# A change to a kernel

A Trainium2 kernel in Tile. Each change is traced through the code before it is run; then its result is given, and at the end why.

## The inputs

From the reference program:

~~~python
D_MODEL = 1024
BATCH = 1
SEQ = 1024
DEPTH = 2
DEC_BATCH = 1
DEC_SEQ = 64
PAST_LEN = 256
CHUNK = 64
N_MIXERS = 2
N_ATTN = (DEPTH + 1) // 2
N_HGRN = DEPTH // 2
N_HEADS = 16
N_KV = 4
HEAD_DIM = 64
GROUP = N_HEADS // N_KV
ROT_DIM = HEAD_DIM // 4
ROPE_THETA = 500000.0
WINDOW = 128
WIN_CHUNKS = WINDOW // CHUNK
Q_DIM = N_HEADS * HEAD_DIM
KV_DIM = N_KV * HEAD_DIM
HG_EXPAND = 128
HG_HEADS = D_MODEL // HG_EXPAND
HG_DK = HG_EXPAND
HG_DV = D_MODEL // HG_HEADS
HG_F = HG_HEADS * HG_DK
D_FF = 4 * D_MODEL
EPS = 1e-5
kernel_name = "hybrid_swa_sink_hgrn2_stream_step"
_drawn_inputs = setup_inputs
def setup_inputs(seed: int = 0) -> dict:
    key = jax.random.key(seed)
    ks = jax.random.split(key, 20)
    f32 = jnp.float32
    def nrm(k, shape, scale):
        return jax.random.normal(k, shape, f32) * scale
    cache_rows = min(WINDOW, PAST_LEN)
    return {
        "x_prompt": nrm(ks[0], (BATCH, SEQ, D_MODEL), 1.0),
        "x_sample": nrm(ks[1], (DEC_BATCH, DEC_SEQ, D_MODEL), 1.0),
        "cache_k": nrm(ks[2], (N_ATTN, DEC_BATCH, cache_rows, N_KV, HEAD_DIM), 1.0),
        "cache_v": nrm(ks[3], (N_ATTN, DEC_BATCH, cache_rows, N_KV, HEAD_DIM), 1.0),
        "state_s": nrm(ks[4], (N_HGRN, DEC_BATCH, HG_HEADS, HG_DK, HG_DV), 0.5),
        "mixer_norm": 1.0 + nrm(ks[5], (DEPTH, D_MODEL), 0.01),
        "mlp_norm": 1.0 + nrm(ks[6], (DEPTH, D_MODEL), 0.01),
        "attn_w_qkv": nrm(ks[7], (N_ATTN, D_MODEL, Q_DIM + 2 * KV_DIM), D_MODEL ** -0.5),
        "attn_w_o": nrm(ks[8], (N_ATTN, Q_DIM, D_MODEL), Q_DIM ** -0.5),
        "attn_sinks": nrm(ks[9], (N_ATTN, N_HEADS), 0.5),
        "hgrn_w_in": nrm(ks[10], (N_HGRN, D_MODEL, 2 * HG_F + 2 * D_MODEL), D_MODEL ** -0.5),
        "hgrn_lb": nrm(ks[11], (N_HGRN, HG_F), 1.0),
        "hgrn_out_norm": 1.0 + nrm(ks[12], (N_HGRN, HG_DV), 0.01),
        "hgrn_w_o": nrm(ks[13], (N_HGRN, D_MODEL, D_MODEL), D_MODEL ** -0.5),
        "mlp_w_up": nrm(ks[14], (DEPTH, D_MODEL, D_FF), D_MODEL ** -0.5),
        "mlp_w_down": nrm(ks[15], (DEPTH, D_FF, D_MODEL), D_FF ** -0.5),
        "final_norm": 1.0 + nrm(ks[16], (D_MODEL,), 0.01),
    }
def setup_inputs(seed=0):
    import zlib
    import numpy as np
    out = dict(_drawn_inputs(seed))
    spreads = {}
    factors = {'state_s': 7.595,
     'mixer_norm': 5.296,
     'mlp_norm': 4.599,
     'attn_sinks': 8.0,
     'hgrn_out_norm': 8.0,
     'final_norm': 5.687}
    for name, (base, spread) in spreads.items():
        noise = np.random.default_rng([zlib.crc32(name.encode()), seed]).standard_normal(out[name].shape)
        drawn = base * np.exp(spread * noise) if base else spread * noise
        out[name] = __import__('jax').numpy.asarray(drawn.astype(out[name].dtype))
    for name, factor in factors.items():
        out[name] = (out[name] * factor).astype(out[name].dtype)
    return out
~~~

## The kernel

This version passes the check below. Parts that the changes do not touch are left out, as marked.

~~~python
import math
from contextlib import ExitStack
import concourse.bass as bass
import concourse.tile as tile
from concourse import mybir
from concourse.masks import make_identity
F32 = mybir.dt.float32
F32R = mybir.dt.float32r
U8 = mybir.dt.uint8
BF16 = mybir.dt.bfloat16
AF = mybir.ActivationFunctionType
ALU = mybir.AluOpType
AX = mybir.AxisListType
PSUM = bass.MemoryType.PSUM
P = 128
D = 1024
KT = D // P
TP = 1024
TS = 64
T = TP + TS
CH64 = ((0, 384), (384, 384), (768, 320))
CH3 = ((0, 364), (364, 362), (726, 362))
CHF = ((0, 416), (416, 416), (832, 256))
CH4 = ((0, 272), (272, 272), (544, 272), (816, 272))
TH = T // 2
GROUPS = (4, 8, 6, 8, 6)
NH = 16
NKV = 4
HD = 64
NF = 32
EPS = 1e-5
NLEV = 5
NA = 6
NB = 6
class Trunk:
    def __init__(self, ctx, tc, A, O):
        self.ctx, self.tc, self.nc, self.A, self.O = ctx, tc, tc.nc, A, O
        nc = self.nc
        self.cp = ctx.enter_context(tc.tile_pool(name="const", bufs=1))
        self.wp = ctx.enter_context(tc.tile_pool(name="weights", bufs=2))
# ... lines 41 to 43 left out
        self.xp = [None] * 4
        self.xh = [cp.tile([P, T], F32R, name=f"xh{k}") for k in range(KT)]
        self.xl = [cp.tile([P, T], F32R, name=f"xl{k}") for k in range(KT)]
        self.ident = cp.tile([P, P], F32, name="ident")
        self.ones = cp.tile([P, P], F32, name="ones")
        self.eps = cp.tile([P, 1], F32, name="eps")
        self.gains = cp.tile([P, 5, KT], F32, name="gains")
        nc.sync.dma_start(self.gains[:], A["gains"])
    def new_norm(self):
        self.due = {0, 1, 2}
        self.ss = self.rstd = self.cp.tile([P, T], F32, name="ss", tag="ss")
    def pair(self, p, dt=F32):
        return self.cp.tile([P, 2, T], dt, name=f"pair{p}", tag=f"pair{p}")
    def x(self, k):
        return self.xp[k // 2][:, k % 2, :]
    def consts(self):
        nc = self.nc
        make_identity(nc, self.ident[:])
        nc.vector.memset(self.ones[:], 1.0)
        nc.vector.memset(self.eps[:], EPS)
    def weight(self, src, n=8, into=None):
        w = []
        into = into or self.wtiles()
        for a in range(0, n, 4):
            b = min(4, n - a)
            raw = self.raw()
            self.queue.dma_start(raw[:, :b, :], src[:, a:a + b, :])
            w += self.parts(raw[:, :b, :], [t[:, a:a + b, :] for t in into])
        return w
    def raw(self):
        return self.wp.tile([P, 4, P], F32, name="raw", tag="raw", bufs=3)
    def wtiles(self):
        self.half = None
        return [self.wp.tile([P, 8, P], F32R, name=f"w{t}", tag=f"w{t}", bufs=2) for t in ("hi", "lo")]
    def parts(self, raw, into=None):
        nc = self.nc
        n = raw.shape[1]
        if into is None:
            if self.half:
                ts, a, self.half = self.half, 4, None
            else:
                ts, a = self.wtiles(), 0
                self.half = ts
            into = [t[:, a:a + n, :] for t in ts]
        hi, lo = into
        nc.scalar.copy(hi, raw)
        nc.vector.tensor_sub(lo, raw, hi.bitcast(F32))
        return [(hi[:, k, :], lo[:, k, :]) for k in range(n)]
    def product(self, w, ins, c, ps=None):
        nc = self.nc
        s, n = self.CH[c]
        ps = ps or self.bank()
        last = len(ins) - 1
        for i, ((wh, wl), (ih, il)) in enumerate(zip(w, ins)):
            nc.tensor.matmul(ps[:, :n], wh, ih[:, s:s + n], start=i == 0, stop=False)
            nc.tensor.matmul(ps[:, :n], wh, il[:, s:s + n], start=False, stop=False)
            nc.tensor.matmul(ps[:, :n], wl, ih[:, s:s + n], start=False, stop=i == last)
        return ps[:, :n], s, n
    def scaled(self, c, bank=None):
        if c in self.due:
            self.due.remove(c)
            self.norm_scale(c, bank([P, 512]) if bank else self.bank())
    def banks(self, ctx, name, n):
        self.mm = ctx.enter_context(self.tc.tile_pool(name=name, bufs=n, space=PSUM))
    def bank(self):
        return self.mm.tile([P, 512], F32, name="mm", tag="mm")
    def xin(self):
        return [(self.xh[k], self.xl[k]) for k in range(KT)]
    def scale_part(self, gi, k, c):
        nc = self.nc
        s, n = self.CH[c]
        x = self.x(k)[:, s:s + n]
        g = self.gains[:, gi, k:k + 1]
        nc.scalar.activation(self.xh[k][:, s:s + n], x, AF.Copy, scale=g)
        nc.vector.scalar_tensor_tensor(self.xl[k][:, s:s + n], x, g, self.xh[k][:, s:s + n].bitcast(F32),
                                       ALU.mult, ALU.subtract)
    def square_part(self, k, c, sq=None, engine=None):
        nc = self.nc
        s, n = self.CH[c]
        x = self.x(k)[:, s:s + n]
        if k == 0:
            nc.scalar.activation(self.ss[:, s:s + n], x, AF.Square)
        else:
            sq = sq or self.small(n, k % 2)
            nc.scalar.activation(sq[:, :n], x, AF.Square)
            return (engine or nc.vector).tensor_add(self.ss[:, s:s + n], self.ss[:, s:s + n], sq[:, :n])
    def small(self, n, i):
        if n <= 8:
            return self.wp.tile([P, 8], F32, name="s", tag=f"s{i}", bufs=1)
        if n <= 384:
            return self.wp.tile([P, 384], F32, name="n", tag=f"n{i}", bufs=1)
        return self.big.tile([P, 512], F32, name="m", tag=f"m{i}", bufs=1)
    def inv_root(self, out, ps, n, dim):
        nc = self.nc
        v, y = self.small(n, 0), self.small(n, 1)
        nc.scalar.activation(out, ps, AF.Ln, bias=self.eps[:, 0:1], scale=1.0 / dim)
        nc.vector.tensor_scalar(v[:, :n], ps, 1.0 / dim, EPS, ALU.mult, ALU.add)
        nc.scalar.activation(out, out, AF.Exp, scale=-0.5)
        nc.scalar.activation(y[:, :n], out, AF.Square)
        nc.vector.tensor_mul(y[:, :n], y[:, :n], v[:, :n])
        nc.vector.tensor_scalar(y[:, :n], y[:, :n], -0.5, 1.5, ALU.mult, ALU.add)
        nc.vector.tensor_mul(out, out, y[:, :n])
    def norm_scale(self, c, ps):
        nc = self.nc
        s, n = self.CH[c]
        nc.tensor.matmul(ps[:, :n], self.ones[:], self.ss[:, s:s + n], start=True, stop=True)
        self.inv_root(self.rstd[:, s:s + n], ps[:, :n], n, D)
    def split(self, k, c):
        nc = self.nc
        s, n = self.CH[c]
        nc.scalar.copy(self.xh[k][:, s:s + n], self.x(k)[:, s:s + n])
        nc.vector.tensor_sub(self.xl[k][:, s:s + n], self.x(k)[:, s:s + n], self.xh[k][:, s:s + n].bitcast(F32))
    def attention(self):
        nc, tc, A, O = self.nc, self.tc, self.A, self.O
        with ExitStack() as ctx:
            ap = ctx.enter_context(tc.tile_pool(name="attn", bufs=1))
            self.CH = CH64
            self.banks(ctx, "mmA", 3)
            psA = ctx.enter_context(tc.tile_pool(name="psA", bufs=1, space=PSUM))
# ... lines 163 to 172 left out
            vt = ap.tile([P, 2, T], F32, name="vt", tag="qs", bufs=2)
            ps = []
            for c in range(3):
                for k in range(KT):
                    self.scale_part(0, k, c)
                for t in range(2):
                    b = psA.tile([P, 512], F32, name="v", tag=("sc", "pt")[c - 1], bufs=2) if c else None
                    ps.append(self.product(wv[t], self.xin(), c, b)[0])
            for c in range(3):
                for k in range(KT):
                    self.square_part(k, c, k and ap.tile([P, 384], F32, name="sq", tag=f"t{k % 2}", bufs=3))
# ... lines 184 to 187 left out
            sink = ap.tile([P, 8], F32, name="sink")
            nsink = ap.tile([P, 8], F32, name="nsink")
# ... lines 190 to 197 left out
            vtok = ap.tile([P, 10, 256], F32, name="vtok")
            nc.vector.memset(vtok[0:64, 9, :], 0.0)
            nc.sync.dma_start(vtok[:, 8, :], A["cache_v"])
            ptts = self.cp.tile([P, T], F32, name="ptts", tag="ss")
            ptts = [ptts[:, 384 * u:384 * u + 384].rearrange("p (n t) -> p n t", t=P) for u in range(2)]
            pbuf = [ap.tile([P, 2, 384], F32, name=f"p{i}") for i in range(2)]
            vone = [ap.tile([P, 2, 64], F32, name=f"vone{i}") for i in range(3)]
            for t in pbuf + vone:
                nc.gpsimd.memset(t[:], 0.0)
            def values(t):
                nc.sync.dma_start(O["v"][t], vt[:, t, TP - 128:T])
                for b in range(0, 9, 4):
                    pt = psA.tile([P, 4, P], F32, name="pt", tag="pt", bufs=2)
                    if b < 8:
                        for i in range(4):
                            nc.tensor.transpose(pt[:, i, :], vt[:, t, (b + i) * P:(b + i + 1) * P], self.ident[:])
                        nc.scalar.copy(vtok[:, b:b + 4, t * P:(t + 1) * P], pt[:])
                    else:
                        nc.tensor.transpose(pt[:, 0, :], vt[:, t, T - P:T], self.ident[:])
                        nc.scalar.copy(vtok[64:, 9, t * P:(t + 1) * P], pt[64:, 0, :])
            kd = [ap.tile([P, 1216], F32, name=f"kd{g}") for g in range(NKV)]
            for g in range(NKV):
                nc.sync.dma_start(kd[g][:, T:], A["cache_k"][g])
            def rope(pa, pb, place):
                wa, wb = self.weight(A["w_qkv"][pa]), self.weight(A["w_qkv"][pb])
                for c in range(3):
                    ps, s, n = self.product(wa, self.xin(), c)
                    t0 = ap.tile([P, 384], F32, name="t0", tag="t0", bufs=3)[:, :n]
                    t1 = ap.tile([P, 384], F32, name="t1", tag="t1", bufs=3)[:, :n]
# ... lines 227 to 230 left out
                    for half, (u, tab_, op) in enumerate(((t0, sr, ALU.subtract), (t1, cr, ALU.add))):
                        t2 = ap.tile([P, 384], F32, name="t2", tag="t2", bufs=2)[:, :n]
# ... lines 233 to 235 left out
                    yield
            def place_k(half, u, s, n):
                for j in range(NKV):
                    src = u[32 * j:32 * j + 32, :]
                    for r in (32 * half, 64 + 32 * half):
                        (nc.gpsimd if r < 64 else nc.sync).dma_start(kd[j][r:r + 32, s:s + n], src)
                if s + n == T:
                    nc.sync.dma_start(O["k"][half], u[:, TP - 128 - s:n])
# ... lines 244 to 246 left out
            def q_group(g, qs):
                qs.append(ap.tile([P, 17, 2, 64], F32, name="qs", tag="qs", bufs=2))
                def place_q(half, u, s, n):
                    for j in range(4):
                        src = u[32 * j:32 * j + 32, :].rearrange("p (c t) -> p c t", t=64)
                        r = 64 * (j // 2) + 32 * half
                        dst = qs[0][r:r + 32, s // 64:(s + n) // 64, j % 2, :]
                        (nc.gpsimd if g == 0 and r >= 64 else nc.sync).dma_start(dst, src)
                yield from rope(4 + 2 * g, 5 + 2 * g, place_q)
            def heads(g, qs):
                o = self.xp[g] = self.pair(g)
                def scores(m):
# ... lines 259 to 265 left out
                    nmax = ap.tile([P, 2, 2], F32, name="nmax", tag="nmax", bufs=3)
                    den = ap.tile([P, 2, 2], F32, name="den", tag="den", bufs=3)
                    es = ap.tile([P, 2, 2], F32, name="es", tag="es", bufs=3)
                    ps = [psA.tile([P, 2, 256], F32, name="sc", tag="sc", bufs=2) for u in range(2)]
# ... lines 270 to 299 left out
                def values_(m, cs, ni, nu, den, pb):
                    kts = range(0 if 0 < m < 8 else 1, 3)
                    for u in range(2):
                        pt = psA.tile([P, 4, P], F32, name="pt", tag="pt", bufs=2)
# ... lines 304 to 306 left out
                    po = psA.tile([P, 2, 2, 128], F32, name="po", tag="po")
                    dv = slice(g * 64, g * 64 + 64)
                    for u in range(2):
                        def term(kt, out, v, start, stop):
                            nc.tensor.matmul(out, ptts[u][:, kt, :], v, start=start, stop=stop)
# ... lines 312 to 321 left out
                    ob = ap.tile([P, 4, 64], F32, name="ob", tag="ob")
# ... lines 323 to 325 left out
                    pq = psA.tile([P, 4, 128], F32, name="pq", tag="po")
# ... lines 327 to 339 left out
            def drain(g):
                for _ in g:
                    pass
            def mixed(main, fill, num):
                acc = 0.0
                for _ in main:
                    acc += num
                    while acc >= 1.0:
                        acc -= 1.0
                        next(fill, None)
                drain(fill)
# ... lines 351 to 357 left out
            self.queue = nc.sync
    def mix_out(self, wa, res, na):
        nc = self.nc
        def take(p):
            for k in (2 * p, 2 * p + 1):
                for c in range(3):
                    self.split(k, c)
            self.xp[p] = self.pair(p)
            nc.sync.dma_start(self.xp[p][:], res[:, 2 * p:2 * p + 2, :])
# ... lines 367 to 374 left out
        take(3)
    def mix_acc(self, w, ins, d, c):
        ps, s, n = self.product(w, ins, c)
        self.nc.vector.tensor_add(self.x(d)[:, s:s + n], self.x(d)[:, s:s + n], ps)
    def mix_rest(self, wa, wb, op, na):
        self.new_norm()
        ins = self.xin()
        def squares(k):
            for c in range(len(self.CH)):
                self.square_part(k, c)
        self.CH = CH64
        for d in range(6):
            if d >= na:
                w = self.weight(wa[d])
            elif d % 4 == 0:
                w = self.weight(wb[:, 2 * d:min(2 * na, 2 * d + 8), :], min(8, 2 * (na - d)))
            for c in range(3):
                if d < na:
                    self.mix_acc(w[2 * (d % 4):2 * (d % 4) + 2], ins[6:], d, c)
                else:
                    self.mix_acc(w, ins, d, c)
            squares(d)
            if d % 2:
                op.b11(d // 2)
                op.t24(d // 2)
        ws = [self.weight(wa[d]) for d in (6, 7)]
        self.CH = CH4
        for c in range(4):
            for d in (6, 7):
                self.mix_acc(ws[d - 6], ins, d, c)
        for j in range(2):
            for d in (6, 7):
                for c in (2 * j, 2 * j + 1):
                    self.square_part(d, c)
            if j == 0:
                for p in range(3):
                    op.b12(p)
                op.b11(3)
                op.b12(3)
        for p in range(3):
            op.t3(p)
    def recurrence(self):
        nc, tc, A, O = self.nc, self.tc, self.A, self.O
        with ExitStack() as ctx:
            hp = ctx.enter_context(tc.tile_pool(name="hgrn", bufs=1))
            self.CH = CH64
            self.banks(ctx, "mmB", 3)
            pb = ctx.enter_context(tc.tile_pool(name="psB", bufs=4, space=PSUM))
            def bank(shape):
                return pb.tile(shape, F32, name="pb", tag="pb")
            lb = hp.tile([P, 8], F32, name="lb")
            om = hp.tile([P, 8], F32, name="om")
            on = hp.tile([P, 1], F32, name="on")
            masks = hp.tile([P, 512], U8, name="masks")
            reset = hp.tile([P, T], BF16, name="reset")
            mf = hp.tile([P, 512], F32, name="mf", tag="tmp", bufs=2)
# ... lines 431 to 444 left out
            sct = [hp.tile([P, 9, P], F32, name=f"sct{i}") for i in range(1)]
            for t in sct:
                nc.gpsimd.memset(t[:], 0.0)
            for p in range(4):
                nc.sync.dma_start(self.xd[:, 2 * p:2 * p + 2, :], self.xp[p][:])
                self.xp[p] = None
            def sig(out, z, sign):
                nc.scalar.activation(out, z, AF.Exp, scale=-sign)
                nc.scalar.activation(out, out, AF.Ln, bias=1.0)
                nc.scalar.activation(out, out, AF.Exp, scale=-1.0)
            def proj(piece):
                w = self.weight(A["w_in"][piece])
                z = hp.tile([P, T], F32, name="z", tag="z", bufs=3)
# ... lines 458 to 467 left out
            def tmp():
                return hp.tile([P, T], F32, name="tmp", tag="tmp", bufs=2)
            def gates(h):
                r = {}
                z = proj(8 + h)
                r["f"] = f = hp.tile([P, T], F32, name="f", tag="f")
                bk = self.pair(3) if h % 2 else hp.tile([P, 2, T], F32, name="bk", tag="bk")
# ... lines 475 to 484 left out
                r["q"] = q = hp.tile([P, 9, 192], F32, name="q", tag="q", bufs=2)
# ... lines 486 to 494 left out
                r["v"] = v = hp.tile([P, 9, P], F32, name="v", tag="v", bufs=2)
                for b0 in range(0, 9, 4):
                    pt = pb.tile([P, 4, P], F32, name="pv", tag="pv", bufs=1)
# ... lines 498 to 505 left out
            def gate(h):
                z = proj(24 + h)
                t = tmp()
                sig(t[:], z[:], 1.0)
                nc.vector.scalar_tensor_tensor(z[:], z[:], on[:, 0:1], t[:], ALU.mult, ALU.mult)
                return z
            def mix(h, r):
# ... lines 513 to 567 left out
                eb = hp.tile([P, 17], F32, name="eb", tag="eb", bufs=2)
# ... lines 569 to 590 left out
                kt = hp.tile([P, 9, P], F32, name="kt", tag="kt", bufs=1)
# ... lines 592 to 600 left out
                st = hp.tile([P, 11, P], F32, name="st", tag="st", bufs=1)
# ... lines 602 to 618 left out
            def tail(h, sc, v, q, st, g):
                p = h // 2
                if h % 2 == 0:
                    self.xp[p] = self.pair(p) if h < 6 else hp.tile([P, 2, T], F32, name="o", tag="bk")
                ov = self.x(h)
                for b0 in range(0, 9, 3):
                    po = bank([P, 3, P])
                    q2 = hp.tile([P, 3], F32, name="hss", tag="hss", bufs=2)
# ... lines 627 to 629 left out
                    for i in range(3):
# ... lines 631 to 637 left out
                        sq = self.wp.tile([P, 384], F32, name="hsq", tag="n1", bufs=1)[:, :P]
                        nc.scalar.activation(sq[r_, :], po[r_, i, :], AF.Square, accum_out=q2[r_, i:i + 1])
                    rs = hp.tile([P, 3], F32, name="hrs", tag="hrs", bufs=2)
                    self.inv_root(rs[:], q2[:], 3, P)
                    on_ = self.wp.tile([P, 384], F32, name="hon", tag="n0", bufs=1).rearrange("p (n t) -> p n t", t=P)
# ... lines 643 to 658 left out
    def operands(self, gi, ep, up):
        nc = self.nc
        eh, el = ([ep.tile([P, T], F32R, name=f"e{t}{i}", tag=f"e{t}{i}") for i in range(6)] for t in "hl")
        B = {}
        for p in range(4):
            B["b11", p] = eh[p], el[p], 0
            B["t2", p] = eh[p], el[p], 1
            B["t4", p] = eh[4 + p // 2], el[4 + p // 2], p % 2
            B["t3", p] = self.xh[p], self.xl[p], 0
            B["b21", p] = self.xh[p], self.xl[p], 1
            B["t1", p] = B["b12", p] = self.xh[4 + p], self.xl[4 + p], 0
            B["b22", p] = self.xh[4 + p], self.xl[4 + p], 1
        B = {k: (h[:, TH * i:TH * i + TH], l[:, TH * i:TH * i + TH]) for k, (h, l, i) in B.items()}
        d1 = [None] * 4
        def tt():
            return up.tile([P, TH], F32, name="tt", tag="tt", bufs=3)[:]
        def quarter(p, i, j):
            return self.xp[p][:, i, TH * j:TH * j + TH], self.gains[:, gi, 2 * p + i:2 * p + i + 1]
        def scaled(dst, x, g):
            hi, lo = dst
            nc.scalar.activation(hi, x, AF.Copy, scale=g)
            nc.vector.scalar_tensor_tensor(lo, x, g, hi.bitcast(F32), ALU.mult, ALU.subtract)
        def split(dst, x):
            hi, lo = dst
            nc.scalar.copy(hi, x)
            nc.vector.tensor_sub(lo, x, hi.bitcast(F32))
        class Ops:
            def __getitem__(_, k):
                return B[k]
            def b11(_, p):
                scaled(B["b11", p], *quarter(p, 0, 0))
            def b12(_, p):
                scaled(B["b12", p], *quarter(p, 0, 1))
            def odd(_, p):
                scaled(B["b21", p], *quarter(p, 1, 0))
                scaled(B["b22", p], *quarter(p, 1, 1))
            def t1(_, p):
                scaled(B["t1", p], d1[p], quarter(p, 0, 0)[1])
            def t24(_, p):
                (x21, gb), (x22, _b), ga = quarter(p, 1, 0), quarter(p, 1, 1), quarter(p, 0, 0)[1]
                d1[p] = up.tile([P, TH], F32, name="d1", tag="d1", bufs=4)[:]
                nc.vector.tensor_sub(d1[p], quarter(p, 0, 1)[0], quarter(p, 0, 0)[0])
                g22, t2, t4 = tt(), tt(), tt()
                nc.scalar.activation(g22, x22, AF.Copy, scale=gb)
                nc.vector.scalar_tensor_tensor(t2, d1[p], ga, g22, ALU.mult, ALU.subtract)
                split(B["t2", p], t2)
                nc.vector.scalar_tensor_tensor(t4, x21, gb, t2, ALU.mult, ALU.add)
                split(B["t4", p], t4)
            def t3(_, p):
                (x12, ga), (x22, gb) = quarter(p, 0, 1), quarter(p, 1, 1)
                g22, t3 = tt(), tt()
                nc.scalar.activation(g22, x22, AF.Copy, scale=gb)
                nc.vector.scalar_tensor_tensor(t3, x12, ga, g22, ALU.mult, ALU.subtract)
                split(B["t3", p], t3)
        return Ops()
    def up(self, ctx, layer, op, up):
        nc = self.nc
        pu = ctx.enter_context(self.tc.tile_pool(name=f"pu{layer}", bufs=4, space=PSUM))
        def acc():
            return pu.tile([P, 2, 512], F32, name="pu", tag="pu")[:, :, :TH // 2]
        def cols(t):
            return t.rearrange("p (c n) -> p c n", c=2)
        turn, work = {}, []
        def room(name):
            i = turn[name] = turn.get(name, -1) + 1
            if name == "y":
                return work[i // 4 % 2][:, i % 4, :]
            j = 2 * ("s1", "s2", "s3", "c").index(name) + i % 2
            return work[2 + j // 4][:, j % 4, :]
        def norm(j, ps):
            out = self.rstd[:, TH * j:TH * j + TH]
            for c in range(2):
                nc.tensor.matmul(ps[:, c, :], self.ones[:], cols(out)[:, c, :], start=True, stop=True)
            v, y = (up.tile([P, TH], F32, name="tt", tag="tt", bufs=3)[:] for i in range(2))
            nc.vector.tensor_scalar(cols(v), ps, 1.0 / D, EPS, ALU.mult, ALU.add)
            nc.scalar.activation(out, v, AF.Ln)
            nc.scalar.activation(out, out, AF.Exp, scale=-0.5)
            nc.scalar.activation(y, out, AF.Square)
            nc.vector.tensor_mul(y, y, v)
            nc.vector.tensor_scalar(y, y, -0.5, 1.5, ALU.mult, ALU.add)
            nc.vector.tensor_mul(out, out, y)
        def whole(t, ps, i):
            w = self.parts(raw(t, i, self.wp))
            for p in range(4):
                for j in range(2):
                    for c in range(2):
                        for n, (x, y) in enumerate(((0, 0), (0, 1), (1, 0))):
                            nc.tensor.matmul(ps[j][:, c, :], w[p][x], cols(op[f"b{i + 1}{j + 1}", p][y])[:, c, :],
                                             start=i == p == n == 0, stop=i == 1 and p == 3 and n == 2)
        def raw(t, i, pool):
            r = self.raw() if pool is self.wp else pool.tile([P, 4, P], F32, name="raw", tag="raw", bufs=2)
            nc.sync.dma_start(r[:], self.A["w_up"][layer, t, i])
            return r[:]
        def mul(ps, w, name, more=False):
            for p in range(4):
                (wh, wl), (ih, il) = w[p], op[name, p]
                for c in range(2):
                    for i, (a, b) in enumerate(((wh, ih), (wh, il), (wl, ih))):
                        nc.tensor.matmul(ps[:, c, :], a, cols(b)[:, c, :], start=not more and p == i == 0,
                                         stop=p == 3 and i == 2, skip_group_check=True)
        def finish(t, j, a):
            y = room("y")
            r = self.rstd[:, TH * j:TH * j + TH]
            nc.vector.scalar_tensor_tensor(cols(y), a, 0.0, cols(r), ALU.max, ALU.mult)
            nc.scalar.activation(y, y, AF.Square)
            nc.gpsimd.dma_start(self.yk[layer][t, :, TH * j:TH * j + TH], y)
        def plus(name, ps, b):
            t = cols(room(name))
            nc.vector.tensor_tensor(t, ps, b, ALU.add)
            return t
        pn = [acc(), acc()]
        ps = [acc(), acc()]
        whole(0, ps, 0)
        self.half = None
# ... lines 773 to 777 left out
        ps = [ps, [acc(), acc()]]
# ... lines 779 to 784 left out
        for p in range(4):
            nc.sync.dma_start(self.xk[layer][:, 2 * p:2 * p + 2, :], self.xp[p][:])
        work += [self.pair(p).rearrange("p a (b n) -> p (a b) n", b=2) for p in range(4)]
        self.xp = [None] * 4
        for t in range(2):
            for j in range(2):
                finish(t, j, ps[t][j])
        def diff(tag, n, f, a, b):
            if tag == "q":
                t = up.tile([P, 4, P], F32, name=tag, tag=tag, bufs=n)[:]
            else:
                t = up.tile([P, TH], F32, name=tag, tag=tag, bufs=n)[:, :4 * P].rearrange("p (k n) -> p k n", k=4)
            f(t, a, b)
            return t
        add, sub = nc.vector.tensor_add, nc.vector.tensor_sub
        for m in range(1, NF // 2):
            ta, tb = 2 * m, 2 * m + 1
            a11 = raw(ta, 0, self.wp)
            b1, b2, b3, b4 = (acc() for i in range(4))
# ... lines 804 to 812 left out
            mul(b3, self.parts(q3), "t3")
            s3 = plus("s3", b3, s2)
            mul(b4, self.parts(q1), "t1")
            finish(tb, 1, plus("c", b4, s3))
            a12 = raw(ta, 1, up)
            mul(b1, self.parts(a12), "b21", True)
            finish(ta, 0, b1)
            mul(b3, self.parts(a22), "t4", True)
            finish(tb, 0, plus("c", b3, s2))
            q4 = diff("tt", 3, add, a12, q2)
            mul(b4, self.parts(q4), "b22", True)
            finish(ta, 1, plus("c", b4, s2))
    def down(self, ctx, layer, final, ep):
        nc, tc, A = self.nc, self.tc, self.A
        self.banks(ctx, f"pd{layer}", 8)
        hp = ctx.enter_context(tc.tile_pool(name=f"down{layer}", bufs=1))
        self.CH = CH3
        def hidden(t, hh, hl):
            y = hl[:].bitcast(F32)
            nc.gpsimd.dma_start(y, self.yk[layer][t])
            nc.scalar.copy(hh[:], y)
            nc.vector.tensor_sub(hl[:], y, hh[:].bitcast(F32))
            return hh, hl
        def normed(c, ks):
            s, n = self.CH[c]
            for k in ks:
                y = hp.tile([P, 416], F32, name="y", tag="y", bufs=4)
                nc.vector.scalar_tensor_tensor(y[:, :n], self.x(k)[:, s:s + n], self.gains[:, 4, k:k + 1],
                                               self.rstd[:, s:s + n], ALU.mult, ALU.mult)
                nc.sync.dma_start(self.O["y"][:, k, s:s + n], y[:, :n])
        k0 = 0
        for g, n in enumerate(GROUPS):
            last = g == len(GROUPS) - 1
            hs = []
            for i in range(n):
                if g % 2:
                    h = self.xh[i], self.xl[i]
                else:
                    h = (ep.tile([P, T], F32R, name=f"e{t}{i}", tag=f"e{t}{i}") for t in "hl")
                hs.append(hidden(k0 + i, *h))
            if not g:
                self.xp = [self.pair(p) for p in range(4)]
                for p in range(4):
                    nc.sync.dma_start(self.xp[p][:], self.xk[layer][:, 2 * p:2 * p + 2, :])
            if last:
                self.new_norm()
            def part(d, into=None):
                return self.weight(A["w_down"][layer, d, :, k0:k0 + n, :], n, into)
            if last and final:
                self.CH, self.big = CHF, hp
                order = (6, 7, 0, 1, 2, 3, 4, 5)
                ws = {d: part(d, [t[i][:, :n * P].rearrange("p (n t) -> p n t", t=P) for t in (self.xh, self.xl)])
                      for d, i in zip(range(KT), order)}
                for c in range(3):
                    for d in range(KT):
                        self.mix_acc(ws[d], hs, d, c)
                        done = self.square_part(d, c)
                        if c and d == 2:
                            self.scaled(c - 1)
                            normed(c - 1, (range(KT), range(3))[c - 1])
                self.scaled(2)
                with tc.issue_after(done.ins):
                    normed(1, range(3, KT))
                    normed(2, range(KT))
                return
            for d in range(KT):
                w = part(d)
                for c in range(3):
                    self.mix_acc(w, hs, d, c)
                if last:
                    for c in range(3):
                        self.scale_part(2, d, c)
                        if d:
                            self.square_part(d - 1, c)
            k0 += n
        for c in range(3):
            self.square_part(KT - 1, c)
    def mlp(self, layer, wa, wb, na, final):
        tc = self.tc
        with ExitStack() as ctx:
            ep = ctx.enter_context(tc.tile_pool(name=f"mlp{layer}", bufs=1))
            with ExitStack() as c2:
                up = c2.enter_context(tc.tile_pool(name=f"up{layer}", bufs=1))
                with ExitStack() as c3:
                    self.banks(c3, f"mr{layer}", 8)
                    op = self.operands(1 + 2 * layer, ep, up)
                    self.mix_rest(wa, wb, op, na)
                with ExitStack() as c3:
                    self.up(c3, layer, op, up)
            with ExitStack() as c2:
                self.down(c2, layer, final, ep)
    def run(self):
        A = self.A
        self.attention()
        self.mlp(0, A["w_oa"], A["w_ob"], NA, False)
        self.recurrence()
        self.mlp(1, A["hw_oa"], A["hw_ob"], NB, True)
_PERM = list(range(0, 8)) + list(range(16, 40)) + list(range(8, 16)) + list(range(40, 64))
def _masks():
    import numpy as np
    m = np.zeros((P, 512), np.float32)
    s = np.arange(P)
    for lev in range(NLEV + 1):
        h = 32 >> lev
        for c in range(64):
            seg = c // h
            m[:, lev * 64 + c] = (s // (2 * h) == seg) & (s % (2 * h) < h)
    m[:, 384:] = np.eye(P)
    return m
def _rope():
    import numpy as np
    pos = np.concatenate([np.arange(TP), 256 + np.arange(TS)]).astype(np.float32)
    inv = (500000.0 ** (-(np.arange(8, dtype=np.float64) * 2.0) / 16.0)).astype(np.float32)
    ang = (pos[:, None] * inv[None, :]).astype(np.float32).astype(np.float64)
    c = np.ones((32, T), np.float32)
    s = np.zeros((32, T), np.float32)
    c[:8] = np.cos(ang).T
    s[:8] = np.sin(ang).T
    return np.stack([np.tile(c, (4, 1)), np.tile(s, (4, 1))], axis=1)
def _pieces(w, cols):
    import numpy as np
    w = w[:, cols]
    k, n = w.shape
    return np.ascontiguousarray(w.reshape(k // P, P, n // P, P).transpose(2, 1, 0, 3))
def _wo(w, na):
    import numpy as np
    p = w.reshape(KT, P, KT, P).transpose(2, 1, 0, 3)
    b = p[:na, :, 6:, :].transpose(1, 0, 2, 3).reshape(P, 2 * na, P)
    return np.ascontiguousarray(p), np.ascontiguousarray(b)
def layout(i):
# ... lines 943 to 947 left out
    for part in (0, 1):
        cols += [1024 + 64 * j + d for j in range(NKV) for d in _PERM[32 * part:32 * part + 32]]
    for g in range(NKV):
        for part in (0, 1):
# ... lines 952 to 958 left out
    a["hw_oa"], a["hw_ob"] = _wo(i["hgrn_w_o"][0], NB)
    a["w_in"] = _pieces(i["hgrn_w_in"][0], slice(None))
    a["w_up"] = i["mlp_w_up"].reshape(2, 4, 2, P, NF, P).transpose(0, 4, 2, 3, 1, 5)
    a["w_down"] = i["mlp_w_down"].reshape(2, NF, P, KT, P).transpose(0, 3, 2, 1, 4)
    a["gains"] = np.stack([i["mixer_norm"][0], i["mlp_norm"][0], i["mixer_norm"][1], i["mlp_norm"][1],
                           i["final_norm"]]).reshape(5, KT, P).transpose(2, 0, 1)
    a["sinks"] = np.repeat(i["attn_sinks"][0].reshape(8, 2).T, 64, axis=0)
    ck = i["cache_k"][0, 0][:, :, _PERM].transpose(1, 2, 0)
# ... lines 967 to 975 left out
OUTS = {"y": (P, KT, T), "k": (2, P, 192), "v": (2, P, 192), "s": (8, P, 2, P), "tail": (2, 64, 256)}
def restore(r):
# ... lines 978 to 987 left out
    return (c(y[None, :TP]), c(y[None, TP:]), c(k[None, None, :128]), c(v[None, None, :128]), c(s[0][None, None]),
            c(ks[None, None]), c(vs[None, None]), c(s[1][None, None]))
def build(tc, A, O, xd, xk, yk):
    nc = tc.nc
    with ExitStack() as ctx:
        t = Trunk(ctx, tc, A, O)
        t.xd, t.xk, t.yk = xd, xk, yk
        t.nc.gpsimd.dma_start(O["tail"], A["tail"])
        t.run()
def kernel(**inputs):
# ... lines 998 to 1002 left out
    A = {k: nc.dram_tensor("in_" + k, a.shape, mybir.dt.from_np(a.dtype), kind="ExternalInput").ap()
         for k, a in arrays.items()}
    O = {k: nc.dram_tensor("out_" + k, s, F32, kind="ExternalOutput").ap() for k, s in OUTS.items()}
    xd = nc.dram_tensor("x_keep", (P, KT, T), F32, kind="Internal").ap()
    xk = [nc.dram_tensor(f"x_mlp{l}", (P, KT, T), F32, kind="Internal").ap() for l in range(2)]
    yk = [nc.dram_tensor(f"y_mlp{l}", (NF, P, T), F32, kind="Internal").ap() for l in range(2)]
    with tile.TileContext(nc, schedule_with_timeline_sim=True) as tc:
        build(tc, A, O, xd, xk, yk)
    r = run_bass_kernel_spmd(nc, [{"in_" + k: a for k, a in arrays.items()}], core_ids=[0])
    return restore({k: r.results[0]["out_" + k] for k in OUTS})
~~~

## The check

Each version is built for the chip and then run in the instruction-level simulator with its race detector on. The run must end, and the outputs must be finite and agree with the reference within bounds. A version can fail by a data race, a semaphore race, a deadlock, NaN or inf, wrong values, a read of memory that it has not written, or a refusal by the build. The simulator fills memory that was never written with NaN and refuses most reads of bytes that still belong to an earlier tile. Tile gives a tile its slot at its first write; tiles of one tag take their slots in the order in which the code first writes them, while other ready work may be reordered; a deadlock over slots is found when the kernel is built. The race detector takes semaphore waits and drains, with what follows from them, as order. Queue order serves between TensorE's matmuls and transposes, except in the row-tile case below; on another engine it does not order a compute instruction's write after an earlier compute instruction's read, whatever the distance. It also counts as data races, when nothing orders them, two engines on one PSUM bank and 32-partition quadrant, reads included; two matmuls from different row tiles of one tiling mode into one bank and quadrant; and two Pool instructions in which different Q7 cores both read or both write the same 16 partitions, the cores being counted from each operand's start partition. A wait on an engine's compute instruction covers its earlier compute instructions. Most reads of SBUF or PSUM bytes last written under another tensor's name are refused, padding included.

## Change 1, to the kernel above

~~~diff
--- before.py
+++ after.py
@@ -23,7 +23,15 @@
 CHF = ((0, 416), (416, 416), (832, 256))
 CH4 = ((0, 272), (272, 272), (544, 272), (816, 272))
 TH = T // 2
-GROUPS = (4, 8, 6, 8, 6)
+PRODS = (
+    (((1, 0), "+", (1, 1)), "b11", ((1, 0, "+"), (1, 1, "-")), ("e0", "e2", "x0", "x2")),
+    (((1, 1),), "b21-b11", ((1, 0, "+"), (0, 0, "+")), ("e4", "x4", "x6", "x0")),
+    (((0, 1), "-", (1, 1)), "b21+b22", ((0, 0, "+"),), ("e0", "e2", "x2", "x4")),
+    (((0, 0), "+", (0, 1)), "b22", ((0, 0, "-"), (0, 1, "+")), ("e4", "x0", "x6", "x2")),
+    (((0, 0), "+", (1, 1)), "b11+b22", ((0, 0, "+"), (1, 1, "+")), ("e0", "e2", "x4", "e4")),
+    (((0, 0),), "b12-b22", ((0, 1, "+"), (1, 1, "+")), ("x0", "x2", "x6", "x4")),
+    (((1, 0), "-", (0, 0)), "b11+b12", ((1, 1, "+"),), ("e0", "e2", "e4", "x0")),
+)
 NH = 16
 NKV = 4
 HD = 64
@@ -658,7 +666,8 @@
                 pass
     def operands(self, gi, ep, up):
         nc = self.nc
-        eh, el = ([ep.tile([P, T], F32R, name=f"e{t}{i}", tag=f"e{t}{i}") for i in range(6)] for t in "hl")
+        eh, el = self.eh, self.el = [[ep.tile([P, T], F32R, name=f"e{t}{i}", tag=f"e{t}{i}") for i in range(6)]
+                                     for t in "hl"]
         B = {}
         for p in range(4):
             B["b11", p] = eh[p], el[p], 0
@@ -711,11 +720,11 @@
                 nc.vector.scalar_tensor_tensor(t3, x12, ga, g22, ALU.mult, ALU.subtract)
                 split(B["t3", p], t3)
         return Ops()
-    def up(self, ctx, layer, op, up):
-        nc = self.nc
-        pu = ctx.enter_context(self.tc.tile_pool(name=f"pu{layer}", bufs=4, space=PSUM))
-        def acc():
-            return pu.tile([P, 2, 512], F32, name="pu", tag="pu")[:, :, :TH // 2]
+    def keep(self, layer, name, p, t):
+        i = [n for _, n, _, _ in PRODS].index(name)
+        self.nc.gpsimd.dma_start(self.yk[layer][i, p // 2, :, p % 2, :], t)
+    def up(self, layer, op, up, acc):
+        nc = self.nc
         def cols(t):
             return t.rearrange("p (c n) -> p c n", c=2)
         turn, work = {}, []
@@ -761,7 +770,11 @@
             r = self.rstd[:, TH * j:TH * j + TH]
             nc.vector.scalar_tensor_tensor(cols(y), a, 0.0, cols(r), ALU.max, ALU.mult)
             nc.scalar.activation(y, y, AF.Square)
-            nc.gpsimd.dma_start(self.yk[layer][t, :, TH * j:TH * j + TH], y)
+            return y
+        def mixed(p, f, na, a, sign, nb, b):
+            t = up.tile([P, TH], F32, name="d1", tag="d1", bufs=4)[:]
+            f(t, a, b)
+            self.keep(layer, na + sign + nb, p, t)
         def plus(name, ps, b):
             t = cols(room(name))
             nc.vector.tensor_tensor(t, ps, b, ALU.add)
@@ -769,7 +782,6 @@
         pn = [acc(), acc()]
         ps = [acc(), acc()]
         whole(0, ps, 0)
-        self.half = None
         for p in range(4):
             op.odd(p)
         for j in range(2):
@@ -786,9 +798,15 @@
             nc.sync.dma_start(self.xk[layer][:, 2 * p:2 * p + 2, :], self.xp[p][:])
         work += [self.pair(p).rearrange("p a (b n) -> p (a b) n", b=2) for p in range(4)]
         self.xp = [None] * 4
-        for t in range(2):
-            for j in range(2):
-                finish(t, j, ps[t][j])
+        (y11, y12), (y21, y22) = ([finish(t, j, ps[t][j]) for j in range(2)] for t in range(2))
+        add, sub = nc.vector.tensor_add, nc.vector.tensor_sub
+        self.keep(layer, "b11", 0, y11)
+        self.keep(layer, "b22", 0, y22)
+        mixed(0, add, "b11", y11, "+", "b22", y22)
+        mixed(0, sub, "b21", y21, "-", "b11", y11)
+        mixed(0, add, "b21", y21, "+", "b22", y22)
+        mixed(0, sub, "b12", y12, "-", "b22", y22)
+        mixed(0, add, "b11", y11, "+", "b12", y12)
         def diff(tag, n, f, a, b):
             if tag == "q":
                 t = up.tile([P, 4, P], F32, name=tag, tag=tag, bufs=n)[:]
@@ -796,7 +814,6 @@
                 t = up.tile([P, TH], F32, name=tag, tag=tag, bufs=n)[:, :4 * P].rearrange("p (k n) -> p k n", k=4)
             f(t, a, b)
             return t
-        add, sub = nc.vector.tensor_add, nc.vector.tensor_sub
         for m in range(1, NF // 2):
             ta, tb = 2 * m, 2 * m + 1
             a11 = raw(ta, 0, self.wp)
@@ -813,80 +830,147 @@
             mul(b3, self.parts(q3), "t3")
             s3 = plus("s3", b3, s2)
             mul(b4, self.parts(q1), "t1")
-            finish(tb, 1, plus("c", b4, s3))
+            y22 = finish(tb, 1, plus("c", b4, s3))
+            self.keep(layer, "b22", m, y22)
             a12 = raw(ta, 1, up)
             mul(b1, self.parts(a12), "b21", True)
-            finish(ta, 0, b1)
+            y11 = finish(ta, 0, b1)
+            self.keep(layer, "b11", m, y11)
+            mixed(m, add, "b11", y11, "+", "b22", y22)
             mul(b3, self.parts(a22), "t4", True)
-            finish(tb, 0, plus("c", b3, s2))
+            y21 = finish(tb, 0, plus("c", b3, s2))
+            mixed(m, sub, "b21", y21, "-", "b11", y11)
+            mixed(m, add, "b21", y21, "+", "b22", y22)
             q4 = diff("tt", 3, add, a12, q2)
             mul(b4, self.parts(q4), "b22", True)
-            finish(ta, 1, plus("c", b4, s2))
-    def down(self, ctx, layer, final, ep):
+            y12 = finish(ta, 1, plus("c", b4, s2))
+            mixed(m, sub, "b12", y12, "-", "b22", y22)
+            mixed(m, add, "b11", y11, "+", "b12", y12)
+    def down(self, layer, final, hp, acc):
         nc, tc, A = self.nc, self.tc, self.A
-        self.banks(ctx, f"pd{layer}", 8)
-        hp = ctx.enter_context(tc.tile_pool(name=f"down{layer}", bufs=1))
-        self.CH = CH3
-        def hidden(t, hh, hl):
-            y = hl[:].bitcast(F32)
-            nc.gpsimd.dma_start(y, self.yk[layer][t])
-            nc.scalar.copy(hh[:], y)
-            nc.vector.tensor_sub(hl[:], y, hh[:].bitcast(F32))
-            return hh, hl
+        self.CH = CH4
+        def pair_of(slot):
+            i = int(slot[1])
+            return [(self.eh, self.el) if slot[0] == "e" else (self.xh, self.xl)][0], (i, i + 1)
+        def load(j, i):
+            (hs, ls), n = pair_of(PRODS[j][3][i])
+            for q, k in enumerate(n):
+                y = ls[k][:].bitcast(F32)
+                nc.gpsimd.dma_start(y, self.yk[layer][j, 2 * i + q].rearrange("p a n -> p (a n)"))
+                nc.scalar.copy(hs[k][:], y)
+                nc.vector.tensor_sub(ls[k][:], y, hs[k][:].bitcast(F32))
+        def raw(m, block, i, own):
+            r = self.raw() if own else hp.tile([P, 4, P], F32, name="raw", tag="raw", bufs=3)
+            nc.sync.dma_start(r[:], A["w_down"][layer, 2 * m + block[0], :, block[1], 4 * i:4 * i + 4, :])
+            return r[:]
+        def weights(a, m, i):
+            r = raw(m, a[0], i, True)
+            if len(a) > 1:
+                q = hp.tile([P, 4, P], F32, name="q", tag="q", bufs=2)[:]
+                nc.vector.tensor_tensor(q, r, raw(m, a[2], i, False), ALU.add if a[1] == "+" else ALU.subtract)
+                r = q
+            return self.parts(r)
+        def mul(ps, w, j, i, cs, first, last):
+            (hs, ls), n = pair_of(PRODS[j][3][i])
+            for k in range(4):
+                t, o = n[k // 2], TH * (k % 2)
+                for c in cs:
+                    s = slice(o + TH // 2 * c, o + TH // 2 * c + TH // 2)
+                    for x, (a, b) in enumerate(((0, hs), (0, ls), (1, hs))):
+                        done = nc.tensor.matmul(ps[:, c, :], w[k][a], b[t][:, s], start=first and k == x == 0,
+                                                stop=last and k == 3 and x == 2)
+            return done
+        def evacuate(ps, m, outs, cs=(0, 1)):
+            n = TH // 2
+            for r, h, f in outs:
+                for t, u in [(self.xp[m][:, r, TH * h:TH * h + TH].rearrange("p (c n) -> p c n", c=2), ps)] \
+                        if len(cs) == 2 else [(self.xp[m][:, r, TH * h + n * c:TH * h + n * c + n], ps[:, c, :]) for c in cs]:
+                    nc.vector.tensor_tensor(t, t, u, ALU.add if f == "+" else ALU.subtract)
+        def scale(k, cs):
+            if not final:
+                for c in cs:
+                    self.scale_part(2, k, c)
+        def square(k, cs):
+            for c in cs:
+                done = self.square_part(k, c)
+            return done
         def normed(c, ks):
             s, n = self.CH[c]
             for k in ks:
-                y = hp.tile([P, 416], F32, name="y", tag="y", bufs=4)
+                y = hp.tile([P, 272], F32, name="y", tag="y", bufs=6)
                 nc.vector.scalar_tensor_tensor(y[:, :n], self.x(k)[:, s:s + n], self.gains[:, 4, k:k + 1],
                                                self.rstd[:, s:s + n], ALU.mult, ALU.mult)
                 nc.sync.dma_start(self.O["y"][:, k, s:s + n], y[:, :n])
-        k0 = 0
-        for g, n in enumerate(GROUPS):
-            last = g == len(GROUPS) - 1
-            hs = []
-            for i in range(n):
-                if g % 2:
-                    h = self.xh[i], self.xl[i]
-                else:
-                    h = (ep.tile([P, T], F32R, name=f"e{t}{i}", tag=f"e{t}{i}") for t in "hl")
-                hs.append(hidden(k0 + i, *h))
-            if not g:
-                self.xp = [self.pair(p) for p in range(4)]
-                for p in range(4):
-                    nc.sync.dma_start(self.xp[p][:], self.xk[layer][:, 2 * p:2 * p + 2, :])
-            if last:
+        def norm(c):
+            self.norm_scale(c, acc()[:, 0, :])
+        H0, H1 = (0, 1), (2, 3)
+        self.xp = [None] * 4
+        for i in range(4):
+            load(0, i)
+        done = None
+        for j, (a, name, outs, slots) in enumerate(PRODS):
+            end = j == len(PRODS) - 1
+            for m in range(4):
+                order = list(range(4))
+                if m == 3:
+                    i = 3 if end else slots.index(PRODS[j + 1][3][3])
+                    order = [i] + [k for k in order if k != i]
+                ps = acc()
+                if end and final and m == 3:
+                    self.half = None
+                    w = {i: weights(a, m, i) for i in order}
+                    for c in range(2):
+                        for i in order:
+                            mul(ps, w[i], j, i, (c,), i == order[0], i == order[-1])
+                        evacuate(ps, m, outs, (c,))
+                        done = square(7, (2 + c,))
+                        if c == 0:
+                            norm(2)
+                            normed(2, range(3))
+                    norm(3)
+                    with tc.issue_after(done.ins):
+                        normed(2, range(3, KT))
+                        normed(3, range(KT))
+                    return
+                for i in order:
+                    last = mul(ps, weights(a, m, i), j, i, (0, 1), i == order[0], i == order[-1])
+                    if end and m == 3 and i == order[0]:
+                        for k in (0, 1):
+                            scale(k, H0)
+                        scale(0, H1)
+                        scale(1, H1)
+                if j == 0:
+                    self.xp[m] = self.pair(m)
+                    if done:
+                        with tc.issue_after(done.ins):
+                            nc.sync.dma_start(self.xp[m][:], self.xk[layer][:, 2 * m:2 * m + 2, :])
+                    else:
+                        nc.sync.dma_start(self.xp[m][:], self.xk[layer][:, 2 * m:2 * m + 2, :])
+                done = last
+                evacuate(ps, m, outs)
+                if not end and m < 3:
+                    load(j + 1, m)
+                if j == 5:
+                    square(2 * m, H1)
+                if end:
+                    square(2 * m + 1, H1)
+                    if m in (1, 2):
+                        scale(2 * m + 1, H1)
+                    if final and m < 2:
+                        norm(m)
+                        normed(m, range(KT))
+            if not end:
+                load(j + 1, 3)
+            if j == 4:
                 self.new_norm()
-            def part(d, into=None):
-                return self.weight(A["w_down"][layer, d, :, k0:k0 + n, :], n, into)
-            if last and final:
-                self.CH, self.big = CHF, hp
-                order = (6, 7, 0, 1, 2, 3, 4, 5)
-                ws = {d: part(d, [t[i][:, :n * P].rearrange("p (n t) -> p n t", t=P) for t in (self.xh, self.xl)])
-                      for d, i in zip(range(KT), order)}
-                for c in range(3):
-                    for d in range(KT):
-                        self.mix_acc(ws[d], hs, d, c)
-                        done = self.square_part(d, c)
-                        if c and d == 2:
-                            self.scaled(c - 1)
-                            normed(c - 1, (range(KT), range(3))[c - 1])
-                self.scaled(2)
-                with tc.issue_after(done.ins):
-                    normed(1, range(3, KT))
-                    normed(2, range(KT))
-                return
-            for d in range(KT):
-                w = part(d)
-                for c in range(3):
-                    self.mix_acc(w, hs, d, c)
-                if last:
-                    for c in range(3):
-                        self.scale_part(2, d, c)
-                        if d:
-                            self.square_part(d - 1, c)
-            k0 += n
-        for c in range(3):
-            self.square_part(KT - 1, c)
+                for k in range(KT):
+                    square(k, H0)
+            if j == 5:
+                for k in range(2, KT):
+                    scale(k, H0)
+                for k in (2, 4, 6):
+                    scale(k, H1)
+        scale(7, H1)
     def mlp(self, layer, wa, wb, na, final):
         tc = self.tc
         with ExitStack() as ctx:
@@ -897,10 +981,13 @@
                     self.banks(c3, f"mr{layer}", 8)
                     op = self.operands(1 + 2 * layer, ep, up)
                     self.mix_rest(wa, wb, op, na)
-                with ExitStack() as c3:
-                    self.up(c3, layer, op, up)
+                pu = ctx.enter_context(tc.tile_pool(name=f"pu{layer}", bufs=4, space=PSUM))
+                def acc():
+                    return pu.tile([P, 2, 512], F32, name="pu", tag="pu")[:, :, :TH // 2]
+                self.up(layer, op, up, acc)
             with ExitStack() as c2:
-                self.down(c2, layer, final, ep)
+                hp = c2.enter_context(tc.tile_pool(name=f"down{layer}", bufs=1))
+                self.down(layer, final, hp, acc)
     def run(self):
         A = self.A
         self.attention()
@@ -959,7 +1046,7 @@
     a["hw_oa"], a["hw_ob"] = _wo(i["hgrn_w_o"][0], NB)
     a["w_in"] = _pieces(i["hgrn_w_in"][0], slice(None))
     a["w_up"] = i["mlp_w_up"].reshape(2, 4, 2, P, NF, P).transpose(0, 4, 2, 3, 1, 5)
-    a["w_down"] = i["mlp_w_down"].reshape(2, NF, P, KT, P).transpose(0, 3, 2, 1, 4)
+    a["w_down"] = i["mlp_w_down"].reshape(2, NF // 2, 2, P, KT, P).transpose(0, 4, 3, 2, 1, 5)
     a["gains"] = np.stack([i["mixer_norm"][0], i["mlp_norm"][0], i["mixer_norm"][1], i["mlp_norm"][1],
                            i["final_norm"]]).reshape(5, KT, P).transpose(2, 0, 1)
     a["sinks"] = np.repeat(i["attn_sinks"][0].reshape(8, 2).T, 64, axis=0)
@@ -1005,7 +1092,7 @@
     O = {k: nc.dram_tensor("out_" + k, s, F32, kind="ExternalOutput").ap() for k, s in OUTS.items()}
     xd = nc.dram_tensor("x_keep", (P, KT, T), F32, kind="Internal").ap()
     xk = [nc.dram_tensor(f"x_mlp{l}", (P, KT, T), F32, kind="Internal").ap() for l in range(2)]
-    yk = [nc.dram_tensor(f"y_mlp{l}", (NF, P, T), F32, kind="Internal").ap() for l in range(2)]
+    yk = [nc.dram_tensor(f"y_mlp{l}", (7, NF // 4, P, 2, TH), F32, kind="Internal").ap() for l in range(2)]
     with tile.TileContext(nc, schedule_with_timeline_sim=True) as tc:
         build(tc, A, O, xd, xk, yk)
     r = run_bass_kernel_spmd(nc, [{"in_" + k: a for k, a in arrays.items()}], core_ids=[0])
~~~

### Trace

1. The hunks, in order.
- `GROUPS` goes; `PRODS` holds seven products (weight blocks, operand name, outputs, four slots).
- `operands` keeps its `e` tiles as `self.eh, self.el`.
- `up` takes `acc` from outside; new `keep` writes `yk`.
- `finish` returns `y`; `mixed` uses tag `d1`.
- `self.half = None` after `whole(0, ps, 0)` goes.
- The m loop saves y11, y22 and five mixtures.
- `down` is rewritten: loads, weights `raw`/`q`, PSUM from `acc`, chunks CH4.
- `mlp` opens `pu` on the outer stack.
- `w_down` becomes (2, KT, P, 2, 16, P); `yk` becomes (7, 8, P, 2, 544).

2. Is the algebra right? A block is (output parity, hidden parity).
- Product 0, (A21+A22)B11, goes to C21 plus and C22 minus.
- Product 1, A22(B21-B11), goes to C21 and C11.
- Product 2, (A12-A22)(B21+B22), goes to C11.
- Product 3, (A11+A12)B22, goes to C11 minus and C12 plus.
- Product 4, (A11+A22)(B11+B22), goes to C11 and C22.
- Product 5, A11(B12-B22), goes to C12 and C22.
- Product 6, (A21-A11)(B11+B12), goes to C22.
These are Strassen's seven with the right signs.

3. Do saved names and indices match? `na + sign + nb` gives "b11+b22", "b21-b11", "b21+b22", "b12-b22" and "b11+b12", all in `PRODS`, and `f(t, a, b)` subtracts in that order. `keep` writes [i, p//2, :, p%2, :] for p 0..15. `load(j, i)` reads rows 2i+q, so tile q holds p = 4i+2q and 4i+2q+1. In `mul`, `t = n[k // 2]` and `o = TH * (k % 2)` pick p = 4i+k. The weight slice `4 * i:4 * i + 4` with `block[1]` as parity names hidden tile 2p+parity, as do ta = 2m and tb = 2m+1. The new transpose puts output tile first, then partition, parity and pair. All agree.

4. Is every `yk` byte written before its read? p=0 comes from the prologue, p=1..15 from the loop, seven names each. The loads cover exactly 8 rows of each. Tile tracks the DRAM dependency by access pattern, and the writes are traced first.

5. Do slots collide? Product 0 uses e0 e2 x0 x2. During it, loads go to e4, x4 and x6; x0 is loaded after m=3. Product 1 (e4 x4 x6 x0) sees loads into e0 e2 x2, then x4. Product 2 (e0 e2 x2 x4) sees e4 x0 x6, then x2. Product 3 (e4 x0 x6 x2) sees e0 e2 x4, then e4. Product 4 (e0 e2 x4 e4) sees x0 x2 x6, then x4. Product 5 (x0 x2 x6 x4) sees e0 e2 e4, then x0. No load overwrites an operand still needed later, and `slots.index` of the reused slot always finds a member.

6. Do the scaled operands for the next layer collide? After product 5, k 2..7 are scaled in H0 and 2, 4, 6 in H1. Product 6 holds x0 and x1 only. At m=3 slot 3 (x0) is multiplied first, then tiles 0 and 1 are scaled; 3 and 5 follow at m=1 and 2, and 7 at the end. All 32 parts are written once. Product 6 changes only odd tiles in the second half, so each scaled value is final.

7. Sums of squares: H0 is final after product 4, because products 5 and 6 output h=1 only. k=0 comes first in each chunk: H0 after `new_norm`, H1 at product 5, m=0. Evens are done at product 5 and odds at product 6. For the final layer chunks 0 and 1 are normed at m=0 and 1. Chunk 2 has k=7 squared before `norm(2)`, and likewise chunk 3. `small(272)` uses the 384-wide tag, so `self.big` is not needed.

8. PSUM: `acc` gives two banks with 272 columns each, and four buffers fill eight banks. `mr` closes before `pu` opens. `start=first and k == x == 0` fires once per bank c and `stop` once. In the final m=3, bank 0 is evacuated while bank 1 is accumulated; Tile orders same-bank pairs. `norm` takes a fresh buffer, and up to four are live in turn. Each evacuation has one PSUM input, which the Trainium skill's PSUM page permits for VectorE; its output is fp32 in SBUF.

9. Pool nesting: `up` closes while `pu`, opened later, stays open. One pool is SBUF and the other PSUM; within SBUF the order is ep, up, then down, and within PSUM mr, then pu. Stack order holds within each memory. Whether the builder demands one order across memories is not printed.

10. Does `d1` deadlock? Four slots belonged to `d1[p]`, read last by `t1`. `t1` calls `quarter`, which indexes `self.xp[p]`, so it must be traced before `self.xp = [None] * 4`. Its call is in left-out lines, yet the first `mixed` follows that assignment. The slots can be released.

11. `self.half`: assuming four `whole` calls (three left out), the m loop now starts with the other parity. Seven `parts` calls per trip already alternate parity between trips in the passing code. Up may end with a half open; `down` fills the second half of that live tile. In the final block `self.half = None` precedes four `weights` calls, which take two tile pairs, exactly bufs=2. Earlier readers are traced before. `raw` and `q` are consumed within each call, so no cycle.

12. `room("y")` cycles over eight places and each trip makes four, so y11 and y22 survive until `mixed` reads them. WAR with the queued DMAs is tracked.

13. Pairs: `self.pair(m)` is first written after product 0's matmuls, when `work` has no untraced reader. `issue_after(done.ins)` has a matmul and a sync DMA, different engines, hence no edge. `xk` was written whole before `work`.

14. F32R operands: the DMA fills the fp32 view of `ls`, then `hs` and `ls` are rewritten as F32R over all 1088 columns under the same tile names. The `down` pool holds raw 6144, q 4096 and y 6528 bytes, 16768 in all. `up` with tt, d1 and raw alone has 6528 + 8704 + 4096 = 19328, so space is no concern.

15. Precision: sums of fp32 blocks are formed before the hi/lo split and three products are kept, so extra error remains at fp32 scale with mild cancellation.

16. No fault was found. The riskiest access is the load into a slot just used, closed by the `PRODS` slot table and the reordered m=3. What remains is the interleaved pool lifetime and left-out `up` lines. The forecast is a pass.

Verdict before the run: it passes the check (chance of passing: 83 in 100).

### Result

The version passed the check. It also gave the right result on a Trainium2 chip.

## Why change 1 passed

A near version deadlocked:

~~~text
DeadlockException: Deadlock detected!
Tile whi_26824 (needed by I-26826, InstTensorCopy from kernel.py::97) is waiting for a slot of tag 'whi' (without tag= or offset=, a tile's tag is its name) of pool 'weights' (bufs=2); all of that tag's slots are held by whi_26756, whi_26806.
If the tiles on a line above must be live at the same time, raise bufs= for their tag or give some of them another tag.
  line 1095, in kernel: with tile.TileContext(nc, schedule_with_timeline_sim=True) as tc:
~~~

From that version to this one:

~~~diff
--- before.py
+++ after.py
@@ -918,4 +918,5 @@
                 ps = acc()
                 if end and final and m == 3:
+                    self.half = None
                     w = {i: weights(a, m, i) for i in order}
                     for c in range(2):
~~~

The tightest place is the final block, where `w = {i: weights(a, m, i) for i in order}` makes four operands that all stay live until the c=1 matmuls.

`parts` packs two calls into one hi/lo tile pair through `self.half`, and `wtiles` has `bufs=2`. With `self.half = None` first, the four calls take two pairs, exactly the slots available; the older pairs' readers all stand earlier in the code.

Without that line, an open half at entry sends the first call into an older pair. The next two calls fill a second pair, and the fourth needs a third. All three are needed before the first c loop ends.

The message shows this: `whi_26824`, needed by the copy in `parts`, waits on tag 'whi' while `whi_26756` and `whi_26806` hold both slots.

The half was open only if the count of `parts` calls without `into`, since `wtiles` last cleared `self.half` in `mix_rest`, is odd. `down` makes 108 calls before the block, which is even, so the parity comes from `up`: 15 trips of seven calls plus four from `whole`, 109, partly from left-out lines. The slot limit comes from code and message.

The trace in hindsight. The forecast was right. Step 11 decided it: "exactly bufs=2" matches four calls in two pairs, and the near version's deadlock confirms how little room there was.



Step 11's four `whole` calls and seven `parts` calls per trip rest partly on left-out lines, as does the place of the `t1` call in step 10, though `quarter` indexing `self.xp[p]` forces it early. Step 16 named the operand slot table as riskiest; the near run points to the weight pair slots instead.

The pass settles the doubts about pool lifetimes in step 9, the `d1` slots in step 10 and the precision in step 15; the separate chip run also gave the right result.

To carry over. When a change holds several results of a helper that packs two calls into one tile, count tile pairs from the helper's carried state at entry, for both parities, against `bufs`.
